# A change to a kernel

A Trainium2 kernel in raw Bass. Each change is traced through the code before it is run; then its result is given, and at the end why.

## The inputs

From the reference program:

~~~python
D_MODEL = 1024
BATCH = 1
SEQ = 256
DEPTH = 2
GRID_W = 64
CTX_LEN = 256
N_MIXERS = 2
MIXER_ATTN = 0
MIXER_POOL = 1
N_HEADS = 8
HEAD_DIM = 64
V_DIM = 2 * HEAD_DIM
QK_WIDTH = N_HEADS * 2 * HEAD_DIM
V_WIDTH = N_HEADS * V_DIM
ROPE_BASE = 10000.0
ROPE_PAIRS_PER_AXIS = HEAD_DIM // 4
POOL_WINDOWS = (2, 4, 8, 16)
N_POOL_GROUPS = len(POOL_WINDOWS)
POOL_GROUP = D_MODEL // N_POOL_GROUPS
D_FF = -(-8 * D_MODEL // (3 * 256)) * 256
Q_BLOCK = 128
ALPHA = (2.0 * DEPTH) ** 0.25
BETA = (8.0 * DEPTH) ** -0.25
LN_EPS = 1e-5
N_MOD = 6
N_ATTN_LAYERS = (DEPTH + 1) // 2
N_POOL_LAYERS = DEPTH // 2
DEPTH_2 = 1
NORM_EPS = 1e-6
REL_BUCKETS = 32
REL_MAX_DIST = 2048
A_HEADS = 8
A_IDX_HEADS = 4
A_IDX_DIM = 64
A_TOPK_MAX = 256
B_HEADS = 8
B_KV_HEADS = 2
B_GROUP = B_HEADS // B_KV_HEADS
B_CMP_LEN = 32
B_CMP_STRIDE = 16
B_SEL_LEN = 64
B_SEL_TOPK_MAX = 16
B_WINDOW = 512
B_Q_BLOCK = 64
C_GROUPS = ((128, 1), (512, 4), (2048, 16))
C_HEADS_PER_GROUP = 4
C_PAD = 2048
def setup_inputs(seed=0):
    out = dict(first_inputs(seed))
    for name, value in second_inputs(seed + 1).items():
        if name != "x":
            out[name + "_2"] = value
    return out
def setup_inputs(seed=0):
    import zlib
    import numpy as np
    out = dict(_drawn_inputs(seed))
    spreads = {}
    factors = {'b_mod': 4.26,
     'attn_lambda': 8.0,
     'attn_subln_g': 22.889,
     'pool_scale': 20.444,
     'qk_norm_g_2': 3.462}
    for name, (base, spread) in spreads.items():
        noise = np.random.default_rng([zlib.crc32(name.encode()), seed]).standard_normal(out[name].shape)
        drawn = base * np.exp(spread * noise) if base else spread * noise
        out[name] = jnp.asarray(drawn.astype(out[name].dtype))
    for name, factor in factors.items():
        out[name] = (out[name] * factor).astype(out[name].dtype)
    return out
~~~

## The kernel

This version passes the check below. Parts that the changes do not touch are left out, as marked.

~~~python
from contextlib import ExitStack
import numpy as np
import concourse.bass as bass
from concourse import mybir
F32 = mybir.dt.float32
F32R = mybir.dt.float32r
ALU = mybir.AluOpType
ACT = mybir.ActivationFunctionType
AX = mybir.AxisListType.X
P = 128
SEQ = 256
TT = SEQ // P
D = 1024
KC = D // P
NB = 512
PK = 4
HEADS = 8
HD = 64
# ... lines 19 to 21 left out
RMS_EPS = 1e-6
# ... lines 23 to 35 left out
Z_BLOCKS = [(512, 964), (1476, 1860), (1860, 2268), (964, 1476), (2268, 2780),
# ... lines 37 to 39 left out
N_CMP = (SEQ - CMP_LEN) // CMP_STRIDE + 1
C_GROUPS = ((128, 1), (512, 4), (2048, 16))
BUCKETS, MAX_DIST = 32, 2048
REL_HEADS = 28
# ... lines 44 to 46 left out
SS_AQ, SS_AK, SS_BQ, SS_KS, SS_KW, SS_CQ, SS_CK, SS_N = 0, 8, 9, 17, 19, 21, 33, 45
# ... lines 48 to 96 left out
        lo, hi = np.clip(t - w // 2, 0, SEQ), np.clip(t + w - w // 2, 0, SEQ)
# ... lines 98 to 103 left out
def w_panels(a):
    out = []
    def add(key, w, kg, chunks, lo, hi, at=None):
        at = kg * PK if at is None else at
        src = w[at * P:(at + chunks) * P, lo:hi].rearrange("(c p) n -> p c n", p=P)
        out.append((key, [(src, 0, hi - lo)], chunks, hi - lo))
    def ffn(name, w_in, w_out):
        for nb in range(FNB):
            for kg in range(2):
                rows = w_in[kg * PK * P:(kg + 1) * PK * P, :]
                parts = [(rows[:, h * D_FF + nb * 256:h * D_FF + nb * 256 + 256]
# ... lines 115 to 122 stand in the diff
        for nb in range(2):
            add(("wo", nb, kg), a["attn_w_o"][0], kg, PK, nb * NB, nb * NB + NB)
    ffn("ffn0", a["ffn_w_in"][0], a["ffn_w_out"][0])
    out.append((("pool", 0, 0), [(a["pool_w"][0].rearrange("g (c p) n -> p (g c) n", p=P), 0, 256)], 8, 256))
    ffn("ffn1", a["ffn_w_in"][1], a["ffn_w_out"][1])
    w_in = a["w_in_2"][0]
    for nb, (lo, hi) in enumerate(Z_BLOCKS[:Z_BESIDE]):
        for kg in range(2):
# ... lines 131 to 135 left out
    for kind, nb, br, kg in DENSE:
        key = dense_key(kind, nb, br) + (kg,)
# ... lines 138 to 144 left out
    for kg in range(2):
        for nb in range(2):
# ... lines 147 to 149 left out
def build(nc, a, out, scratch):
    panels = w_panels(a)
    panel_at = {key: i for i, (key, *_) in enumerate(panels)}
    with ExitStack() as ctx:
        def sb(name, cols, parts=P):
            return ctx.enter_context(nc.sbuf_tensor(name, [parts, cols], F32))
        def sem(name):
            return ctx.enter_context(nc.semaphore(name))
        def v3(ap, a_):
            return ap.rearrange("p (a b) -> p a b", a=a_)
        def parts(name, cols_, stack=ctx):
            return [stack.enter_context(nc.sbuf_tensor(f"{name}_{x}", [P, cols_], F32R)) for x in ("hi", "lo")]
# ... lines 162 to 165 left out
        with ExitStack() as shared:
            ff_parts = parts("ff", FC * SEQ, shared)
            shared.enter_context(nc.sbuf_tensor("between", [P, 12288 - 2 * FC * SEQ], F32))
            hc_lo = shared.enter_context(nc.sbuf_tensor("hc_lo", [P, KC * 2 * SEQ], F32R))
        with ExitStack() as shared:
            shared.enter_context(nc.sbuf_tensor("under_features", [P, TT * ZW], F32))
# ... lines 172 to 177 left out
        x_tok = sb("x_tok", TT * D)[:].rearrange("p (t n) -> p t n", t=TT)
        y_tok = sb("y_tok", TT * D)[:].rearrange("p (t n) -> p t n", t=TT)
# ... lines 180 to 194 left out
        small = sb("small", 368)
# ... lines 196 to 207 left out
        hT = [v3(p_[:], KC) for p_ in h_parts]
# ... lines 209 to 227 left out
        bias = v3(aux[:, 0:REL_HEADS * SEQ], REL_HEADS)
# ... lines 229 to 257 left out
        banks_raw = ctx.enter_context(nc.psum_tensor("bank", [P, 8 * NB], F32))
        psum = [banks_raw[:, NB * i:NB * i + NB] for i in range(8)]
        filled = [sem(f"bank_filled{i}") for i in range(8)]
        emptied = [sem(f"bank_emptied{i}") for i in range(8)]
        w_landed = [sem(f"w_landed{i}") for i in range(RING)]
        w_used = sem("w_used")
        w_hi, w_lo, w_lo_mix, h_hi = sem("w_hi_by_act"), sem("w_lo_by_dve"), sem("mix_lo_by_pool"), sem("h_hi_done")
        mod_landed = [sem(f"mod_landed{i}") for i in range(MODS)]
        mod_acc = sem("mod_acc")
        x_landed, ctx_landed, c_landed = sem("x_landed"), sem("ctx_landed"), sem("c_landed")
        table_landed, cols_landed, lam_landed = sem("table_landed"), sem("cols_landed"), sem("lam_landed")
        turn_landed, late_tokens = sem("rope_turn_landed"), sem("late_tokens_low")
        ln_landed, g_landed = sem("ln_landed"), {2: sem("g1_bias_landed"), 5: sem("g2_bias_landed")}
        lam_sum, lam_exp, gates_done = sem("lam_sum"), sem("lam_exp"), sem("gates_done")
        pair_hi = sem("pair_out_hi")
        rows_landed, poolm_landed, psc_landed = sem("rows_landed"), sem("pool_m_landed"), sem("pscale_landed")
        srow_done, srow_stored, bias_landed = sem("srow_done"), sem("srow_stored"), sem("bias_landed")
        consts_done, csil_done = sem("consts_done"), sem("csil_done")
        dve_step = sem("dve_step")
        rope_done, x_done, g1_used, g2_used, ln_used = (
            sem("rope_done"), sem("x_done"), sem("g1_used"), sem("g2_used"), sem("ln_rows_used"))
# ... lines 279 to 285 stand in the diff
        rel_used, l_done, exp2_done, p_done = (
            sem("rel_used"), sem("logits_done"), sem("exp2_done"), sem("p_done"))
        cmp_l_done, cmp_exp_done, cmp_p_done, spread_done, v_spread_done = (
            sem("cmp_logits_done"), sem("cmp_exp_done"), sem("cmp_p_done"), sem("spread_done"), sem("v_spread_done"))
        out_stored = sem("out_stored")
# ... lines 291 to 306 left out
        block = ctx.enter_context(nc.Block())
# ... lines 308 to 318 left out
        def wait_emptied(eng, key):
            b, n = where[key]
            eng.wait_ge(emptied[b], n)
# ... lines 322 to 329 left out
        def raw_panel(i):
            _, _, chunks, width = panels[i]
            return ring[i % RING][:, 0:chunks * width].rearrange("p (c n) -> p c n", c=chunks)
        def panel_part(i, x):
            _, _, chunks, width = panels[i]
# ... lines 335 to 350 left out
            def split_to(i):
                while nxt[0] <= min(i, len(panels) - 1):
                    if nxt[0] in ordinal:
                        one(nxt[0])
                    nxt[0] += 1
# ... lines 356 to 358 left out
        def last_panel(stage, nb):
            return max(i for i, (key, *_) in enumerate(panels) if key[:2] == (stage, nb))
# ... lines 361 to 370 left out
        def mod_half_panel(eng, m):
# ... lines 372 to 377 left out
            rows = a["w_mod"][l, :, comp * D:(comp + 1) * D].rearrange("(p j) n -> p j n", j=KC)
            eng.dma_start(modhalf[m % MODS], rows[:, j0:j0 + KC // 2, :]).then_inc(mod_landed[m % MODS], 16)
        def mod_is_row(comp):
            return comp in (2, 5, 6, 7, 8, 11)
        HALF_AT = {("ffn0", nb): m for nb, m in ((0, 8), (1, 9), (3, 10), (4, 11), (6, 12), (7, 13), (9, 14))}
# ... lines 383 to 389 stand in the diff
        NMIN, SUM0, SUM1, MIXED, HEAD = 176, 128, 144, 160, 184
        PAIRS = {"A": 4, "B": 4, "C": 2}
        UNITS2 = [(kind, qt, pr) for kind in "BCA" for qt in range(TT) for pr in range(PAIRS[kind])]
        SEGS = {"A": 1, "B": 2, "C": 3}
        O_BLOCK = {"A": 0, "B": 8, "C": 16}
        pieces = [panel + (tt,) for panel in DENSE for tt in range(TT)]
# ... lines 396 to 458 left out
        def _(pe):
# ... lines 460 to 469 left out
            def fills(ins, key):
                ins.then_inc(filled[where[key][0]], 1)
            def panel(key):
                i = panel_at[key]
                assert i == next_panel[0], key
                next_panel[0] += 1
                if i not in ordinal:
                    wait_landed(pe, i)
                    return [raw_panel(i)]
                wait_hi(pe, i)
                wait_lo(pe, i)
                return [panel_part(i, 0), panel_part(i, 1)]
            def mm(o, l, r, start, stop, **kw):
                return nc.tensor.matmul(o, l, r, start=start, stop=stop, **kw)
            def product(o, ls, rs_, start, stop, **kw):
                pairs = [(0, 0)] if len(ls) == 1 else [(0, 0), (0, 1), (1, 0)]
                for n, (x, y) in enumerate(pairs):
                    ins = mm(o, ls[x], rs_[y], start and n == 0, stop and n == len(pairs) - 1, **kw)
                return ins
            def release(key, ins, filled_key=None):
                if filled_key is None:
                    ins.then_inc(w_used, 1)
                    released[0] += 1
                    done[panel_at[key]] = (w_used, released[0])
                else:
                    b, n = where[filled_key]
                    done[panel_at[key]] = (filled[b], n)
            def gemm(stage, lhs, tts, nb, width, groups, inputs=lambda c: (), pool="gemm"):
# ... lines 498 to 520 stand in the diff
                            bank = psum[where[(stage, nb, tt)][0]]
                            for c in range(lo, hi):
# ... lines 523 to 532 stand in the diff
                        mod_sums(sums[kg])
            def transposes(key, sources, pool="gemm"):
                bank = take(key, pool)
# ... lines 536 to 538 left out
                fills(ins, key)
# ... lines 540 to 552 left out
            def mod_sums(comp):
                pe.wait_ge(mod_acc, 2 * turn_of[comp] + 2)
                if mod_is_row(comp):
                    for half in range(2):
                        bank = take(("mod", comp, half), "misc")
                        fills(mm(bank[:, :], ones[:, :], modacc[:, half, :], True, True), ("mod", comp, half))
                else:
                    bank = take(("mod", comp, 0), "misc")
                    for j in range(KC):
                        ins = mm(bank[:, j:j + 1], modacc_raw[:, j * P:(j + 1) * P], ones[:, 0:1], True, True)
# ... lines 563 to 570 stand in the diff
                        ins = nc.tensor.transpose(bank[:, tt * P:(tt + 1) * P], y_tok[:, tt, ch * P:(ch + 1) * P], ident)
                        if tt == TT - 1:
                            fills(ins, (stage, ch))
            def token_tile(x, c, tt):
                return [x_[:, c, tt * P:(tt + 1) * P] for x_ in x]
            def ffn(name):
                for nb in range(FNB):
# ... lines 578 to 595 stand in the diff
                gemm_by_tile(name + "_out", lambda tt, c: token_tile(ffT, c, tt), OUT_GROUPS,
                             lambda c: ((name, "u", c // 2),), {2: 8, 5: 10} if name == "ffn0" else {})
# ... lines 598 to 757 left out
            def wo(nb, kg, tt):
# ... lines 759 to 807 left out
            for nb in range(2):
                for tt in range(TT):
                    bank = take(("poolw", nb, tt))
                    for g in (2 * nb, 2 * nb + 1):
                        for c in range(2):
                            ins = mm(bank[:, (g % 2) * 256:(g % 2) * 256 + 256],
                                     pooledT[:, 2 * g + c, tt * P:(tt + 1) * P], w[:, 2 * g + c, :],
# ... lines 815 to 823 stand in the diff
                key = dense_key(kind, nb, br)
                if tt == 0:
                    dense_w[key] = panel(key + (kg,))
                if kg == 0:
                    take(key + (tt,), pool)
                width = Z_BLOCKS[nb][1] - Z_BLOCKS[nb][0] if kind == "z" else NB
                bank = psum[where[key + (tt,)][0]][:, 0:width]
                chunks = 2 if (kind, br) == ("branch", 2) else PK
                last = kind == "branch" or kg == 1
# ... lines 833 to 845 left out
            def scores2(u, pool):
# ... lines 847 to 849 left out
                banks = [take(("S2", u, i), pool) for i in range(4 if kind == "C" else 2)]
# ... lines 851 to 893 left out
            def cmp_scores():
                wait_emptied(pe, "kcT")
                banks = [take(("cmpS", half), "cmp") for half in range(2)]
# ... lines 897 to 968 left out
            for nb, (lo, hi) in enumerate(Z_BLOCKS[:Z_BESIDE]):
                gemm("z", lambda tt, c: token_tile(hT, c, tt), range(TT), nb, hi - lo, HALVES,
                     inputs=lambda c: (("z_h", c),), pool="z")
# ... lines 972 to 1008 left out
            def mixed_transposes(half):
                pe.wait_ge(mix_done, half + 1)
                for ch in range(PK * half, PK * half + PK):
                    transposes(("mixed", ch), [y_tok[:, tt, ch * P:(ch + 1) * P] for tt in range(TT)], "mixed")
            mixed_transposes(0)
# ... lines 1014 to 1020 stand in the diff
        def _(act):
            def split_hi(i):
                wait_hi_free(act, i)
                wait_landed(act, i)
                nc.scalar.activation(panel_part(i, 0), raw_panel(i), ACT.Copy).then_inc(w_hi, 1)
# ... lines 1026 to 1032 stand in the diff
            def shifted(shift, scale):
                return lambda ch: dict(bias=modcol[:, shift, ch:ch + 1], scale=modcol[:, scale, ch:ch + 1])
            def row_load(dst, src, sem_):
                act.dma_start(dst, src.partition_broadcast(P)).then_inc(sem_, 16)
            def bias_row(dst, l, comp, sem_):
                row_load(dst, a["b_mod"][l, comp * D:(comp + 1) * D], sem_)
# ... lines 1039 to 1047 left out
            act.dma_start(lam_in, a["attn_lambda"][0].partition_broadcast(P)).then_inc(lam_landed, 16)
            act.dma_start(big[:, 11776:12160], a["const_turn"]).then_inc(turn_landed, 16)
            act.wait_ge(c_landed, 32)
# ... lines 1051 to 1056 stand in the diff
                for part, slot in ((CONTEXT, 2), (LATENT, 0)):
                    kw = shifted(slot, slot + 1)(ch)
                    if ch % 2 == 0:
                        nc.scalar.activation(whole[:, ch, part], bank[:, part], ACT.Identity, **kw)
                    ins = nc.scalar.activation(hcT[0][:, ch, part], bank[:, part], ACT.Identity, **kw)
# ... lines 1062 to 1081 left out
            def query_copy(pr):
                empties(nc.scalar.activation(qT[:, 2 * pr:2 * pr + 2, :], v3(result(act, ("Q", pr))[:, :], 2), ACT.Copy,
                                             scale=-HD ** -0.5), ("Q", pr))
# ... lines 1085 to 1087 left out
            def exps(u):
# ... lines 1089 to 1094 left out
                if u in (8, 9):
                    act.wait_ge(var_done, u - 7)
                for m, dst in enumerate((prob[u % 8], tmp[:, u % 2, :])):
                    o = NMIN + 2 * (u % 4) + m
                    s = (SUM0, SUM1)[m] + u
                    empties(nc.scalar.activation(dst, result(act, ("S", u, m))[:, :], ACT.Exp,
                                                 bias=small[:, o:o + 1], scale=-1.0, accum_out=small[:, s:s + 1]),
# ... lines 1102 to 1104 left out
            def squares(g):
                bank = result(act, ("O", g))
                act.wait_ge(probs_done, 8 * (g // 2) + 8)
                nc.scalar.activation(tmp[:, g % 2, :], bank[:, :], ACT.Square).then_inc(sq_done, 1)
            def o_highs(hg):
                for pr in (2 * hg, 2 * hg + 1):
                    nc.scalar.activation(hT[0][:, 2 * pr:2 * pr + 2, :], v3(result(act, ("oT", pr))[:, :], 2), ACT.Copy,
                                         scale=cols[:, COL_SUB:COL_SUB + 1]).then_inc(h_hi, 1)
            def scores_out(hg):
                first = panel_at[("qkv", 4 + hg, 0)]
# ... lines 1115 to 1170 left out
            o_highs(1)
            for comp in range(2):
# ... lines 1173 to 1178 stand in the diff
            def ffn(name):
                for nb in range(FNB):
                    split_to(last_panel(name + "_in", nb) + 2)
# ... lines 1182 to 1185 left out
                    if name == "ffn1" and nb == 2:
                        ln_load(3)
                    bank = result(act, (name, "g", nb))
# ... lines 1189 to 1194 stand in the diff
            for ch in range(KC):
                empties(nc.scalar.activation(pooledT[:, ch, :], result(act, ("pl", ch))[:, 0:SEQ], ACT.Copy),
                        ("pl", ch))
            split_to(last_panel("pool", 0) + 2)
# ... lines 1199 to 1214 stand in the diff
                    src = v3(result(act, ("ft", b0))[:, 0:n * SEQ], n)
                    if b0 in FT_GAIN:
                        g = COL_QK + FT_GAIN[b0]
                        ins = nc.scalar.activation(ft[:, b0:b0 + n, :], src, ACT.Copy, scale=cols[:, g:g + 1])
                    else:
                        ins = nc.scalar.activation(ft[:, b0:b0 + n, :], src, ACT.Copy)
# ... lines 1221 to 1229 left out
            def z_tile(nb, tt):
# ... lines 1231 to 1233 left out
                if nb < len(Z_SQUARES):
# ... lines 1235 to 1237 left out
                    ins = nc.scalar.activation(z_sq[:, tt, 0:heads * HD], bank[:, at:at + heads * HD], ACT.Square,
                                               scale=rms_z[:, tt:tt + 1])
                empties(ins, ("z", nb, tt))
            def z_out(nb):
                if nb == 0:
                    act.wait_ge(rstd_done, ROOTS_BEFORE_Z)
# ... lines 1244 to 1253 left out
            def dense_out(piece):
# ... lines 1255 to 1257 left out
                if kind == "mix" and kg == 1:
                    at = MIX_Z[nb, br]
                    empties(nc.scalar.activation(z[:, tt, at:at + NB], result(act, ("mix", (nb, br), tt))[:, :], ACT.Tanh,
                                                 scale=rms_half[:, tt:tt + 1]), ("mix", (nb, br), tt))
# ... lines 1262 to 1264 left out
            def exps2(u):
# ... lines 1266 to 1269 left out
                n, width = (4, nk) if kind == "B" else (2, SEGS[kind] * nk)
                for i in range(n):
                    part = logits_of(u)[:, i * width:(i + 1) * width]
                    ins = nc.scalar.activation(part, part, ACT.Exp, bias=small[:, o + i:o + i + 1], scale=-1.0,
                                               accum_out=small[:, o + 4 + i:o + 5 + i])
                ins.then_inc(exp2_done, 1)
            def pair_out(u):
                key, at = out_group(u)
                if at == 3:
# ... lines 1279 to 1281 left out
                    nc.scalar.activation(dst, src, ACT.Copy, scale=0.5).then_inc(pair_hi, 1)
# ... lines 1283 to 1331 left out
            highs("mixed", hT[0], ACT.Copy, chunks=range(PK))
            for piece in DENSE_END[2:]:
# ... lines 1334 to 1340 stand in the diff
        @block.vector
        def _(dve):
            steps = [0]
            V = nc.vector
            def step(ins):
                ins.then_inc(dve_step, 1)
                steps[0] += 1
            def settle():
                dve.wait_ge(dve_step, steps[0])
            def split_lo(i):
                if not lo_by_pool[i]:
                    wait_hi(dve, i)
                    V.tensor_tensor(panel_part(i, 1), raw_panel(i), panel_part(i, 0).bitcast(F32), ALU.subtract)\
# ... lines 1354 to 1356 left out
            def lows(stage, dst, shift=None, scale=None, chunks=range(KC)):
                for ch in chunks:
                    bank = result(dve, (stage, ch))
# ... lines 1360 to 1366 stand in the diff
                    if shift is not None:
                        ins = V.tensor_tensor(dst[1][:, ch, :], full, hi, ALU.subtract)
                    elif scale is not None:
                        ins = V.scalar_tensor_tensor(dst[1][:, ch, :], bank[:, 0:SEQ], scale(ch), hi,
                                                     ALU.mult, ALU.subtract)
                    else:
                        ins = V.tensor_tensor(dst[1][:, ch, :], bank[:, 0:SEQ], hi, ALU.subtract)
# ... lines 1374 to 1435 left out
            def mod_product(m, js=range(KC // 2)):
                if js[0] == 0:
                    dve.wait_ge(mod_landed[m % MODS], 16 * (N_FIRST // MODS + m // MODS + 1))
                    if m == 0:
                        for n in (2, 3):
                            result(dve, ("modcol", n))
                    elif m % 2 == 0:
                        comp = COMPS[m // 2 - 1]
                        result(dve, ("mod", comp, 1 if mod_is_row(comp) else 0))
                w = modhalf[m % MODS]
                for j in js:
                    jj = (m % 2) * (KC // 2) + j
                    c = cs[:, 2 * jj:2 * jj + 1]
                    if jj == 0:
                        ins = V.tensor_scalar(modacc_raw[:, :], w[:, j, :], c, None, ALU.mult)
                    else:
                        settle()
                        if j == 0:
                            dve.wait_ge(mod_acc, m)
                        ins = V.scalar_tensor_tensor(modacc_raw[:, :], w[:, j, :], c, modacc_raw[:, :], ALU.mult, ALU.add)
                    if j < KC // 2 - 1:
                        step(ins)
                    else:
                        ins.then_inc(mod_acc, 1)
# ... lines 1460 to 1536 left out
            rstds, xns = [0], [0]
            def inverse_root():
                rstds[0] += 1
                dve.wait_ge(rstd_done, rstds[0])
            def head_var(g):
# ... lines 1542 to 1548 left out
                V.scalar_tensor_tensor(small[:, 40:44], ssq, 1.0 / P, eps, ALU.mult, ALU.add).then_inc(var_done, 1)
# ... lines 1550 to 1564 left out
            def maxima_and_mixes(hg):
                first = panel_at[("qkv", 4 + hg, 0)]
# ... lines 1567 to 1616 left out
            def residual_piece(stage, gate, nb, tt):
                sl = slice(nb * NB, nb * NB + NB)
                y = y_tok[:, tt, sl]
                empties(V.tensor_tensor(y, result(dve, (stage, nb, tt))[:, :], gate[:, sl], ALU.mult), (stage, nb, tt))
                wait_emptied(dve, (stage, nb, tt))
                step(V.scalar_tensor_tensor(y, x_tok[:, tt, sl], ALPHA, y, ALU.mult, ALU.add))
                settle()
                step(V.bn_stats(small[:, 100 + 12 * tt + 6 * nb:106 + 12 * tt + 6 * nb], y))
            def tile_stats(tt):
# ... lines 1626 to 1653 stand in the diff
                split_to(last + 2)
                lows(stage, hT, shift, scale, range(PK, KC))
            def affine(dst, tt, gain_row, bias_row):
# ... lines 1657 to 1667 stand in the diff
                    if signal is None:
                        step(ins)
                    else:
                        ins.then_inc(signal, 1)
                settle()
                V.memset(small[:, 47:48], 0.0).then_inc(ln_used, 1)
            def fold_norm(slot, l):
                shift, scale = modcol[:, slot, :], modcol[:, slot + 1, :]
# ... lines 1676 to 1683 left out
            def fold_rows(half, t):
                sl = slice(half * NB, half * NB + NB)
                shift, scale = mod_rows[:, 0, sl], mod_rows[:, 1, sl]
# ... lines 1687 to 1693 left out
            def ffn(name):
                for nb in range(FNB):
# ... lines 1696 to 1711 left out
                    if (name, nb) in HALF_AT:
                        mod_product(HALF_AT[(name, nb)], range(KC // 4))
            fold_norm(4, 0)
            residual_stats("wo", g1row, g1_used, last_panel("wo", 1))
            lows_and_splits("ffn0_h", last_panel("wo", 1), mod_col(4), mod_col(5))
# ... lines 1717 to 1741 stand in the diff
                                            ALU.subtract, ALU.mult))
                settle()
            def pool_input(tt):
                hx = hx_tok[:, tt, :]
                V.scalar_tensor_tensor(hx, hx, rstd(tt), mod_rows[:, 0, :], ALU.mult, ALU.add).then_inc(hx_done, 1)
            split_to(last_panel("ffn0_out", 1))
# ... lines 1748 to 1767 left out
            residual_stats("poolw", g1row, g1_used, last_panel("pool", 0) + 1)
            lows_and_splits("ffn1_h", last_panel("pool", 0), mod_col(6), mod_col(7))
            x_from_normalised(2)
            ffn("ffn1")
            g1 = cols[:, COL_N1:COL_N1 + KC]
            step(V.tensor_tensor(ln_cols[:, 4, :], ln_cols[:, 4, :], g1, ALU.mult))
            step(V.tensor_tensor(ln_cols[:, 5, :], ln_cols[:, 5, :], g1, ALU.mult))
# ... lines 1775 to 1796 stand in the diff
                wait_emptied(dve, ("z", nb, 1))
            def head_sums(nb):
# ... lines 1799 to 1802 left out
            def mean_squares(nb, part):
                lo, hi = SS_PARTS[part]
                dve.wait_ge(z_sq_used, nb + 1)
                V.tensor_scalar(ss[:, :, lo:hi], ss[:, :, lo:hi], 1.0 / HD, RMS_EPS, ALU.mult, ALU.add)\
                    .then_inc(var_done, 1)
# ... lines 1808 to 1844 left out
            def compressed():
# ... lines 1846 to 1855 left out
                V.tensor_scalar(small[:, 24:26], small[:, 20:22], 1.0 / HD, RMS_EPS, ALU.mult, ALU.add)\
                    .then_inc(var_done, 1)
# ... lines 1858 to 1875 left out
            def compressed_scores():
                for half in range(2):
                    src = result(dve, ("cmpS", half))[:, 0:P].rearrange("p (t h n) -> p t h n", t=TT, h=4)
                    scale = rs[:, :, SS_BQ + half:SS_BQ + 8:2].unsqueeze(3).broadcast_to([P, TT, 4, N_CMP])
                    empties(V.tensor_tensor(cmp_heads[:, :, half::2, 0:N_CMP], src[:, :, :, 0:N_CMP], scale, ALU.mult),
                            ("cmpS", half))
            def compressed_logits():
# ... lines 1883 to 1891 left out
                V.tensor_tensor(cmp_heads, cmp_heads, over_cmp(c_max), ALU.subtract).then_inc(cmp_l_done, 1)
# ... lines 1893 to 2013 left out
            def weigh(u):
# ... lines 2015 to 2018 left out
                n, width = (4, nk) if kind == "B" else (2, SEGS[kind] * nk)
# ... lines 2020 to 2026 left out
                for i in range(n):
                    part = L[:, i * width:(i + 1) * width]
                    ins = V.tensor_scalar(part, part, f[:, i:i + 1], None, ALU.mult, ALU.add,
                                          accum_out=small[:, 58 + i:59 + i])
# ... lines 2031 to 2122 left out
            lows("mixed", hT, chunks=range(PK, KC))
            def residual(stage, nb, tt):
                x = x_tok[:, tt, nb * NB:nb * NB + NB]
                empties(V.tensor_tensor(x, x, result(dve, (stage, nb, tt))[:, :], ALU.add), (stage, nb, tt))
                wait_emptied(dve, (stage, nb, tt))
            last = last_panel("w_out", 1)
# ... lines 2129 to 2143 stand in the diff
            for nb in range(2):
                for tt in range(TT):
                    residual("ffn2_out", nb, tt)
        @block.gpsimd
        def _(pool):
# ... lines 2149 to 2157 left out
            def inverse_root(src, dst, exponent):
                roots[0] += 1
                pool.wait_ge(var_done, roots[0])
                nc.gpsimd.tensor_tensor(dst, src, exponent, ALU.pow).then_inc(rstd_done, 1)
            def head_roots(part):
                roots[0] += 1
                pool.wait_ge(var_done, roots[0])
# ... lines 2165 to 2170 left out
                ins.then_inc(rstd_done, 1)
# ... lines 2172 to 2189 left out
        @block.sync
        def _(sp):
            def row_load(dst, src, sem_):
                sp.dma_start(dst, src.partition_broadcast(P)).then_inc(sem_, 16)
            mod_first_panel(sp, 0)
            mod_first_panel(sp, 1)
# ... lines 2196 to 2202 stand in the diff
                if i == 2:
                    mod_first_panel(sp, 2)
# ... lines 2205 to 2217 left out
            for nb in range(2):
                for tt in range(TT):
                    wait_emptied(sp, ("ffn2_out", nb, tt))
                    half = slice(nb * NB, nb * NB + NB)
                    sp.dma_start(out[0, tt * P:(tt + 1) * P, half], x_tok[:, tt, half]).then_inc(out_stored, 16)
# ... lines 2223 to 2239 left out
~~~

## The check

Each version is built for the chip and then run in the instruction-level simulator with its race detector on. The run must end, and the outputs must be finite and agree with the reference within bounds. A version can fail by a data race, a semaphore race, a deadlock, NaN or inf, wrong values, a read of memory that it has not written, or a refusal by the build. The simulator fills memory that was never written with NaN and refuses most reads of bytes that still belong to an earlier tile. The race detector takes semaphore waits and drains, with what follows from them, as order. Queue order serves between TensorE's matmuls and transposes, except in the row-tile case below; on another engine it does not order a compute instruction's write after an earlier compute instruction's read, whatever the distance. It also counts as data races, when nothing orders them, two engines on one PSUM bank and 32-partition quadrant, reads included; two matmuls from different row tiles of one tiling mode into one bank and quadrant; and two Pool instructions in which different Q7 cores both read or both write the same 16 partitions, the cores being counted from each operand's start partition. A wait on an engine's compute instruction covers its earlier compute instructions. Most reads of SBUF or PSUM bytes last written under another tensor's name are refused, padding included.

## Change 1, to the kernel above

~~~diff
--- before.py
+++ after.py
@@ -115,8 +115,11 @@
                           .rearrange("(c p) n -> p c n", p=P), h * 256, 256) for h in range(2)]
                 out.append(((name + "_in", nb, kg), parts, PK, 512))
         for kg, (lo, hi) in enumerate(OUT_GROUPS):
-            for nb in range(2):
-                add((name + "_out", nb, kg), w_out, kg, hi - lo, nb * NB, nb * NB + NB, lo)
+            if hi - lo <= PK // 2:
+                add((name + "_out", 0, kg), w_out, kg, hi - lo, 0, 2 * NB, lo)
+            else:
+                for nb in range(2):
+                    add((name + "_out", nb, kg), w_out, kg, hi - lo, nb * NB, nb * NB + NB, lo)
     for nb, kg in QKV_ORDER:
         add(("qkv", nb, kg), a["attn_w_qkv"][0], kg, PK, nb * NB, nb * NB + NB)
     for kg in range(2):
@@ -279,7 +282,7 @@
         var_done, rstd_done = sem("var_done"), sem("rstd_done")
         nmax_done, probs_done, o_done = sem("nmax_done"), sem("probs_done"), sem("o_done")
         sq_done, hx_done, mix_done = sem("sq_done"), sem("hx_done"), sem("mix_done")
-        ssq_done = sem("x_squares_done")
+        ssq_done, y_centred, xn_first = sem("x_squares_done"), sem("y_centred_by_act"), sem("xn_first_tile")
         xn_done, dup_done, k_normed = sem("xn_done"), sem("dup_done"), sem("k_normed")
         z_sq_used = sem("z_squares_used")
         xc_done, ckd_done = sem("xc_done"), sem("ckd_done")
@@ -383,7 +386,8 @@
         HALF_AT.update({("ffn1", 1): 18, ("ffn1", 2): 19})
         COMP_AT = {("ffn0", 0): 9, ("ffn0", 3): 5, ("ffn0", 6): 6, ("ffn0", 9): 7, ("ffn1", 4): 11}
         N_SMALL_LOADS = len(small_loads)
-        ROOTS_BEFORE_Z = 13
+        ROOTS_BEFORE_TILES, ROOTS_BEFORE_Z = 4, 13
+        neg_mean = small[:, 28:29]
         UNITS0 = [(hg, qt, j) for hg in range(2) for qt in range(TT) for j in range(4)]
         def probs_turned(u):
             return aT[:, u % 2, :] if u < 10 else prob[(u - 2) % 8]
@@ -498,23 +502,33 @@
                 banks = {tt: take((stage, nb, tt), pool) for tt in tts}
                 last = groups[-1][1] - 1
                 for kg, (lo, hi) in enumerate(groups):
+                    w = panel((stage, nb, kg))
                     if nb == 0:
-                        for key in inputs(hi - 1):
-                            wait_emptied(pe, key)
-                    w = panel((stage, nb, kg))
-                    for tt in tts:
                         for c in range(lo, hi):
-                            ins = product(banks[tt][:, 0:width], lhs(tt, c), [x[:, c - lo, :] for x in w],
-                                          c == 0, c == last)
-                        if hi - 1 == last:
-                            fills(ins, (stage, nb, tt))
+                            for key in inputs(c):
+                                wait_emptied(pe, key)
+                            for tt in tts:
+                                ins = product(banks[tt][:, 0:width], lhs(tt, c), [x[:, c - lo, :] for x in w],
+                                              c == 0, c == last)
+                                if c == last:
+                                    fills(ins, (stage, nb, tt))
+                    else:
+                        for tt in tts:
+                            for c in range(lo, hi):
+                                ins = product(banks[tt][:, 0:width], lhs(tt, c), [x[:, c - lo, :] for x in w],
+                                              c == 0, c == last)
+                            if hi - 1 == last:
+                                fills(ins, (stage, nb, tt))
                     release((stage, nb, kg), ins, (stage, nb, tts[-1]) if hi - 1 == last else None)
             def gemm_by_tile(stage, lhs, groups, inputs, sums={}, pool="gemm", early=None):
                 last = groups[-1][1] - 1
                 for kg, (lo, hi) in enumerate(groups):
                     final = hi - 1 == last
+                    both = (stage, 1, kg) not in panel_at
                     for nb in range(2):
-                        w = panel((stage, nb, kg))
+                        if nb == 0 or not both:
+                            w = panel((stage, nb, kg))
+                        cut = slice(nb * NB, nb * NB + NB) if both else slice(0, NB)
                         for tt in range(TT):
                             if kg == 0:
                                 take((stage, nb, tt), pool)
@@ -523,10 +537,11 @@
                                 if nb == 0 and tt == 0:
                                     for key in inputs(c):
                                         wait_emptied(pe, key)
-                                ins = product(bank, lhs(tt, c), [x[:, c - lo, :] for x in w], c == 0, c == last)
+                                ins = product(bank, lhs(tt, c), [x[:, c - lo, cut] for x in w], c == 0, c == last)
                             if final:
                                 fills(ins, (stage, nb, tt))
-                        release((stage, nb, kg), ins, (stage, nb, TT - 1) if final else None)
+                        if nb == 1 or not both:
+                            release((stage, 0 if both else nb, kg), ins, (stage, nb, TT - 1) if final else None)
                         if early is not None and (kg, nb) == (0, 0):
                             early()
                     if kg in sums:
@@ -563,8 +578,9 @@
                     fills(ins, ("mod", comp, 0))
             def x_transposes_by_tile(stage, version):
                 for tt in range(TT):
-                    pe.wait_ge(xn_done, version + tt + 1)
                     for ch in range(KC):
+                        if ch % PK == 0:
+                            pe.wait_ge(*((xn_done, 2 * version + 1 + ch // PK) if tt else (xn_first, version + 1)))
                         if tt == 0:
                             take((stage, ch), "gemm" if ch < 6 else "misc")
                         bank = psum[where[(stage, ch)][0]]
@@ -578,18 +594,26 @@
                     banks = [take((name, "g", nb)), take((name, "u", nb))]
                     for kg in range(2):
                         w = panel((name + "_in", nb, kg))
-                        for half in range(2):
-                            for s in range(2):
-                                for c in range(PK):
-                                    if nb == 0 and half == 0 and s == 0:
-                                        wait_emptied(pe, (name + "_h", kg * PK + c))
-                                    lo = half * 256 + s * P
-                                    ins = product(banks[half][:, s * 256:s * 256 + 256],
-                                                  [x[:, c, lo:lo + P] for x in w],
-                                                  [x[:, kg * PK + c, :] for x in hT], kg == 0 and c == 0 and s == 0,
-                                                  kg == 1 and c == PK - 1, skip_group_check=True)
-                            if kg == 1:
-                                fills(ins, (name, "gu"[half], nb))
+                        def block(half, s, c):
+                            lo = half * 256 + s * P
+                            return product(banks[half][:, s * 256:s * 256 + 256], [x[:, c, lo:lo + P] for x in w],
+                                           [x[:, kg * PK + c, :] for x in hT], kg == 0 and c == 0 and s == 0,
+                                           kg == 1 and c == PK - 1, skip_group_check=True)
+                        if (nb, kg) == (0, 0):
+                            for c in range(PK):
+                                wait_emptied(pe, (name + "_h", c))
+                                for half in range(2):
+                                    for s in range(2):
+                                        ins = block(half, s, c)
+                        else:
+                            for half in range(2):
+                                for s in range(2):
+                                    for c in range(PK):
+                                        if nb == 0 and half == 0 and s == 0:
+                                            wait_emptied(pe, (name + "_h", kg * PK + c))
+                                        ins = block(half, s, c)
+                                if kg == 1:
+                                    fills(ins, (name, "gu"[half], nb))
                         release((name + "_in", nb, kg), ins, (name, "u", nb) if kg == 1 else None)
                     if (name, nb) in COMP_AT:
                         mod_sums(COMP_AT[(name, nb)])
@@ -815,9 +839,9 @@
                                      c == 0, c == 1)
                     fills(ins, ("poolw", nb, tt))
             release(("pool", 0, 0), ins, ("poolw", 1, TT - 1))
-            x_transposes_by_tile("ffn1_h", 2)
+            x_transposes_by_tile("ffn1_h", 1)
             ffn("ffn1")
-            x_transposes_by_tile("z_h", 4)
+            x_transposes_by_tile("z_h", 2)
             dense_w = {}
             def dense_piece(piece, pool):
                 kind, nb, br, kg, tt = piece
@@ -1014,7 +1038,7 @@
             dense_piece(DENSE_END[-1], "mixA")
             gemm_by_tile("w_out", lambda tt, c: token_tile(hT, c, tt), HALVES, lambda c: (("mixed", c),), pool="mixA",
                          early=lambda: mixed_transposes(1))
-            x_transposes_by_tile("ffn2_h", 6)
+            x_transposes_by_tile("ffn2_h", 3)
             ffn("ffn2")
             assert next_panel[0] == len(panels)
         @block.scalar
@@ -1026,7 +1050,7 @@
             split_to = splitter(split_hi)
             def highs(stage, dst, func, kw=lambda ch: {}, chunks=range(KC)):
                 for ch in chunks:
-                    if func == ACT.Identity and ch % 2 == 0:
+                    if func == ACT.Identity and ch % 2:
                         nc.scalar.activation(lat_whole[:, ch, :], result(act, (stage, ch))[:, 0:SEQ], func, **kw(ch))
                     nc.scalar.activation(dst[:, ch, :], result(act, (stage, ch))[:, 0:SEQ], func, **kw(ch))\
                         .then_inc(h_hi, 1)
@@ -1051,6 +1075,14 @@
             nc.scalar.activation(cs[:, 0:16].rearrange("p (j c) -> p c j", c=2), cs_in, ACT.Silu).then_inc(csil_done, 1)
             act.wait_ge(lam_sum, 1)
             nc.scalar.activation(lam[:, 2:4], lam[:, 0:2], ACT.Exp).then_inc(lam_exp, 1)
+            centred = [0]
+            def normalise_first(n):
+                act.wait_ge(rstd_done, ROOTS_BEFORE_TILES + 2 * n + 1)
+                y = y_tok[:, 0, :]
+                nc.scalar.activation(y, y, ACT.Identity, bias=neg_mean).then_inc(y_centred, 1)
+                centred[0] += 1
+                act.wait_ge(y_centred, centred[0])
+                nc.scalar.activation(y, y, ACT.Copy, scale=small[:, 32:33]).then_inc(xn_first, 1)
             CONTEXT, LATENT = slice(0, SEQ), slice(SEQ, 2 * SEQ)
             def high_tokens(ch):
                 bank = result(act, ("pre", ch))
@@ -1173,6 +1205,8 @@
                 bias_row(mod_rows[:, comp, :], 1, comp, rows_landed)
             act.dma_start(pool_m, a["const_pool"].rearrange("p (a b) -> p a b", a=TT * 4)).then_inc(poolm_landed, 16)
             row_load(pscale, a["pool_scale"][0], psc_landed)
+            split_to(last_panel("wo", 1) + 1)
+            normalise_first(0)
             split_to(last_panel("wo", 1) + 2)
             def gain(col):
                 return lambda ch: dict(scale=cols[:, col + ch:col + ch + 1])
@@ -1189,6 +1223,9 @@
                     if nb >= 2:
                         wait_emptied(act, (name, "u", nb - 2))
                     empties(nc.scalar.activation(tmp[:, nb % 2, :], bank[:, :], ACT.Silu), (name, "g", nb))
+                split_to(last_panel(name + "_out", 1) + 1)
+                if name == "ffn1":
+                    normalise_first(3)
                 split_to(last_panel(name + "_out", 1) + 2)
             highs("ffn0_h", hT[0], ACT.Identity, shifted(4, 5))
             ffn("ffn0")
@@ -1199,16 +1236,16 @@
             act.wait_ge(g2_used, 1)
             bias_row(g2row, 1, 5, g_landed[5])
             ln_load(2)
+            normalise_first(2)
             highs("ffn1_h", hT[0], ACT.Identity, shifted(6, 7))
             ffn("ffn1")
-            def sum_squares(n):
-                for tt in range(TT):
-                    act.wait_ge(x_done, n + tt + 1)
-                    nc.scalar.activation(y_tok[:, tt, :], x_tok[:, tt, :], ACT.Square,
-                                         accum_out=small[:, 20 + tt:21 + tt]).then_inc(ssq_done, 1)
             highs("z_h", hT[0], ACT.Identity, lambda ch: dict(bias=ln_cols[:, 5, ch:ch + 1],
                                                               scale=ln_cols[:, 4, ch:ch + 1]))
-            sum_squares(0)
+            split_to(last_panel("z", 0) + 1)
+            for tt in range(TT):
+                act.wait_ge(x_done, tt + 1)
+                nc.scalar.activation(y_tok[:, tt, :], x_tok[:, tt, :], ACT.Square,
+                                     accum_out=small[:, 20 + tt:21 + tt]).then_inc(ssq_done, 1)
             def features(*firsts):
                 for b0 in firsts:
                     n = 1 if b0 in (4, 7) else 2
@@ -1334,7 +1371,12 @@
                 next_high(piece)
             highs("mixed", hT[0], ACT.Copy, chunks=range(PK, KC))
             split_to(last_panel("w_out", 1) + 1)
-            sum_squares(TT)
+            for nb in range(2):
+                for tt in range(TT):
+                    wait_emptied(act, ("w_out", nb, tt))
+                    half = slice(nb * NB, nb * NB + NB)
+                    nc.scalar.activation(y_tok[:, tt, half], x_tok[:, tt, half], ACT.Square,
+                                         accum_out=small[:, 20 + 2 * nb + tt:21 + 2 * nb + tt]).then_inc(ssq_done, 1)
             split_to(last_panel("w_out", 1) + 2)
             highs("ffn2_h", hT[0], ACT.Copy, gain(COL_N2))
             ffn("ffn2")
@@ -1360,7 +1402,7 @@
                     highs[0] += 1
                     dve.wait_ge(h_hi, highs[0])
                     full = lat_whole[:, ch, :]
-                    if shift is not None and ch % 2:
+                    if shift is not None and ch % 2 == 0:
                         step(V.tensor_scalar(full, bank[:, 0:SEQ], scale(ch), shift(ch), ALU.mult, ALU.add))
                         settle()
                     hi = dst[0][:, ch, :].bitcast(F32)
@@ -1626,28 +1668,32 @@
                 settle()
                 step(V.bn_aggr(small[:, 124 + 2 * tt:126 + 2 * tt], small[:, 100 + 12 * tt:112 + 12 * tt]))
                 settle()
+                if tt == 0:
+                    step(V.tensor_scalar(neg_mean, mean(0), -1.0, None, ALU.mult))
+                    settle()
                 V.tensor_scalar(small[:, 24 + tt:25 + tt], small[:, 125 + 2 * tt:126 + 2 * tt], LN_EPS, None, ALU.add)\
                     .then_inc(var_done, 1)
             def residual_stats(stage, gate, used, last):
                 split_to(last)
                 residual_piece(stage, gate, 0, 0)
                 residual_piece(stage, gate, 0, 1)
-                split_to(last + 1)
                 residual_piece(stage, gate, 1, 0)
                 tile_stats(0)
                 residual_piece(stage, gate, 1, 1)
                 tile_stats(1)
                 V.memset(small[:, 47:48], 0.0).then_inc(used, 1)
-                for tt in range(TT):
-                    inverse_root()
-                    normalise(tt)
+                inverse_root()
+                inverse_root()
+                normalise_second()
+                split_to(last + 1)
             def mean(tt):
                 return small[:, 124 + 2 * tt:125 + 2 * tt]
             def rstd(tt):
                 return small[:, 32 + tt:33 + tt]
-            def normalise(tt):
-                V.tensor_scalar(y_tok[:, tt, :], y_tok[:, tt, :], mean(tt), rstd(tt),
-                                ALU.subtract, ALU.mult).then_inc(xn_done, 1)
+            def normalise_second():
+                for half in range(2):
+                    y = y_tok[:, 1, half * NB:half * NB + NB]
+                    V.tensor_scalar(y, y, mean(1), rstd(1), ALU.subtract, ALU.mult).then_inc(xn_done, 1)
                 xns[0] += 1
             def lows_and_splits(stage, last, shift, scale):
                 lows(stage, hT, shift, scale, range(PK))
@@ -1657,11 +1703,14 @@
                 step(V.scalar_tensor_tensor(dst, y_tok[:, tt, :], mean(tt), gain_row, ALU.subtract, ALU.mult))
                 settle()
                 return V.scalar_tensor_tensor(dst, dst, rstd(tt), bias_row, ALU.mult, ALU.add)
-            def x_from_normalised(ln, signal=None):
-                dve.wait_ge(xn_done, xns[0])
+            def x_from_normalised(ln, signal=None, between=None):
+                dve.wait_ge(xn_first, xns[0])
+                dve.wait_ge(xn_done, 2 * xns[0])
                 dve.wait_ge(ln_landed, 32 * (ln + 1))
                 for tt in range(TT):
                     step(V.tensor_tensor(x_tok[:, tt, :], y_tok[:, tt, :], ln_rows[:, 0, :], ALU.mult))
+                if between is not None:
+                    between()
                 for tt in range(TT):
                     settle()
                     ins = V.tensor_tensor(x_tok[:, tt, :], x_tok[:, tt, :], ln_rows[:, 1, :], ALU.add)
@@ -1717,25 +1766,25 @@
             x_from_normalised(0)
             ffn("ffn0")
             first = panel_at[("ffn0_out", 0, 0)]
+            split_to(first + 1)
+            mod_product(15, range(2))
             split_to(first + 2)
-            mod_product(15, range(2))
-            split_to(first + 3)
             mod_product(15, range(2, 4))
             for half in range(2):
-                split_to(first + 4 + half)
+                split_to(first + 3 + half)
                 step(fold_rows(half, tmp[:, 0, :]))
                 settle()
-            split_to(first + 6)
+            split_to(first + 5)
             mod_finish(8)
             wait_mod(8)
             dve.wait_ge(psc_landed, 16)
             step(V.tensor_tensor(g1row, g1row, pscale, ALU.mult))
             mod_product(16, range(2))
+            split_to(first + 6)
+            mod_product(16, range(2, 4))
             split_to(first + 7)
-            mod_product(16, range(2, 4))
+            mod_product(17, range(2))
             split_to(first + 8)
-            mod_product(17, range(2))
-            split_to(first + 9)
             mod_product(17, range(2, 4))
             def pool_gain(tt):
                 step(V.scalar_tensor_tensor(hx_tok[:, tt, :], y_tok[:, tt, :], mean(tt), mod_rows[:, 1, :],
@@ -1775,22 +1824,28 @@
             residual_stats("ffn1_out", g2row, g2_used, last_panel("ffn1_out", 1))
             lows_and_splits("z_h", last_panel("ffn1_out", 1), lambda ch: ln_cols[:, 5, ch:ch + 1],
                             lambda ch: ln_cols[:, 4, ch:ch + 1])
-            x_from_normalised(3, x_done)
+            x_from_normalised(3, x_done, lambda: split_to(last_panel("z", 0) + 1))
             def mean_square(n):
                 dve.wait_ge(ssq_done, n)
                 V.tensor_scalar(small[:, 24:26], small[:, 20:22], 1.0 / D, RMS_EPS, ALU.mult, ALU.add)\
                     .then_inc(var_done, 1)
                 inverse_root()
-            split_to(last_panel("z", 0) + 1)
             mean_square(TT)
             step(V.tensor_scalar(rms_half, rms_z, 0.5, None, ALU.mult))
-            def rms_mean(n, tt):
-                dve.wait_ge(ssq_done, n + tt + 1)
-                V.tensor_scalar(small[:, 24 + tt:25 + tt], small[:, 20 + tt:21 + tt], 1.0 / D, RMS_EPS, ALU.mult, ALU.add)\
-                    .then_inc(var_done, 1)
+            def rms_first_half(tt):
+                dve.wait_ge(ssq_done, TT + tt + 1)
+                step(V.tensor_scalar(small[:, 26 + tt:27 + tt], small[:, 20 + tt:21 + tt], 1.0 / D, RMS_EPS,
+                                     ALU.mult, ALU.add))
+            def rms_mean(tt):
+                dve.wait_ge(ssq_done, 2 * TT + tt + 1)
+                settle()
+                V.scalar_tensor_tensor(small[:, 24 + tt:25 + tt], small[:, 22 + tt:23 + tt], 1.0 / D,
+                                       small[:, 26 + tt:27 + tt], ALU.mult, ALU.add).then_inc(var_done, 1)
             def rms_tile(tt):
                 inverse_root()
-                V.tensor_scalar(y_tok[:, tt, :], x_tok[:, tt, :], rstd(tt), None, ALU.mult).then_inc(xn_done, 1)
+                for sl in (slice(0, NB), slice(NB, D)) if tt else (slice(0, D),):
+                    V.tensor_scalar(y_tok[:, tt, sl], x_tok[:, tt, sl], rstd(tt), None, ALU.mult)\
+                        .then_inc(xn_done if tt else xn_first, 1)
             def after_block(nb):
                 split_to(z_ahead(nb))
                 wait_emptied(dve, ("z", nb, 0))
@@ -2129,15 +2184,15 @@
             split_to(last)
             residual("w_out", 0, 0)
             residual("w_out", 0, 1)
+            rms_first_half(0)
+            rms_first_half(1)
+            residual("w_out", 1, 0)
+            rms_mean(0)
+            residual("w_out", 1, 1)
+            rms_tile(0)
+            rms_mean(1)
+            rms_tile(1)
             split_to(last + 1)
-            for tt in range(TT):
-                residual("w_out", 1, tt)
-                V.memset(small[:, 47:48], 0.0).then_inc(x_done, 1)
-                if tt == 0:
-                    rms_mean(TT, 0)
-            rms_tile(0)
-            rms_mean(TT, 1)
-            rms_tile(1)
             lows_and_splits("ffn2_h", last, None, gain(COL_N2))
             ffn("ffn2")
             split_to(last_panel("ffn2_out", 1))
@@ -2196,7 +2251,7 @@
             sp.dma_start(x_tok, a["x"][0].rearrange("(t p) d -> p t d", p=P)).then_inc(x_landed, 16)
             sp.dma_start(y_tok, a["ctx"][0].rearrange("(t p) d -> p t d", p=P)).then_inc(ctx_landed, 16)
             halves_before = {RING: [0], 5: [1], 6: [2], 7: [3], 10: [4, 5], 11: [6], 12: [7], 15: [8], 17: [9], 24: [10],
-                             26: [11], 30: [12], 32: [13], 36: [14], 38: [15], 42: [16], 44: [17], 49: [18], 51: [19]}
+                             26: [11], 30: [12], 32: [13], 36: [14], 38: [15], 41: [16], 43: [17], 48: [18], 50: [19]}
             for i, (key, srcs, chunks, width) in enumerate(panels):
                 for m in halves_before.get(i, []):
                     mod_half_panel(sp, m)
~~~

### Trace

1. Hunks in order.
- `w_panels`: an `_out` group of at most 2 chunks becomes one panel, width 1024, key nb 0.
- Semaphores `y_centred` and `xn_first` are added. `ROOTS_BEFORE_TILES` = 4 and `neg_mean` = small[28] are added.
- PE `gemm`: for nb 0 the loop runs chunk first, then tile, with waits per chunk.
- `gemm_by_tile`: a shared panel is sliced by `cut`.
- `x_transposes_by_tile`: new waits, versions 0, 1, 2, 3.
- PE `ffn`: chunk-outer for (nb, kg) = (0, 0).
- ACT: parity of `lat_whole` flips; `normalise_first` is added; z squares come after a split; `w_out` squares are taken by half.
- DVE: parity, `tile_stats`, `residual_stats`, `normalise_second`, `x_from_normalised`, split indices, rms code.
- SP: `halves_before` shifts from 42 onward.

2. Panel indices. D_FF = 2816, so FC = 22. The `sums` key 5 implies six groups. `OUT_GROUPS` is left out. 22 chunks in six groups of at most 4 fits one group of 2, and 42→41 with 38 kept fits that group being first. QKV takes 0..11, wo 12..15, ffn0_in 16..37, and ffn0_out was 38..49, now 38..48. Pool is 49 and ffn1_in starts at 50. The half-load entries 41, 43, 48, 50 are the old ones minus one. The merged panel holds 2·1024 = 2048 columns, equal to 4·512, so its ring slot is unchanged.

3. Does the panel bookkeeping hold? At kg 0, `both` is true. nb 0 calls `panel((stage, 0, 0))`; nb 1 reuses `w` with `cut` = 512:1024. Release occurs at nb 1 under key nb 0, once. At kg 1 both keys exist and `cut` is 0:512. For `w_out` both keys exist at every kg. `last_panel(stage, 1)` still finds the final group, given the small group first.

4. Could PE and DVE deadlock at `mod_sums(8)` after kg 2? PE needs panels first..first+4 and `mod_acc` 16. DVE completes m = 15 after `split_to(first + 2)`, and `mod_finish(8)` follows `split_to(first + 5)`, past first+4. Product 16 uses a load issued before panel 41, product 17 one issued before 43 and consumed after `split_to(first + 7)` = 45. Even with two mod buffers, load 17 needs product 15, due at split 40; load 18 at 48 needs 16, due at 44; load 19 at 50 needs 17, due at 46. No cycle appears.

5. `gemm`, nb 0: c = 0 starts bank tt0, then bank tt1; c = 7 stops and fills both. Different banks hold the two open groups, so no `first_mm` disturbs the other. The last instruction is tile tts[-1], which is the release's filled key. Each chunk's own `wait_emptied` precedes its read.

6. PE `ffn` (0, 0): does `start` at half 1 destroy something? For c = 0 the order is g/s0 with start, g/s1, u/s0 with start, u/s1. The Trainium skill's PSUM page says `first_mm` clears the bits of the bank, and a later matmul without it overwrites where they are clear. Each s1 follows its bank's only start, so it overwrites at c = 0 and adds at c = 1..3. kg 1 adds and fills. The local name `block` shadows only inside `ffn`.

7. Root counts. Four head roots, then wo 5, 6; ffn0_out 7, 8; poolw 9, 10; ffn1_out 11, 12; `mean_square` 13, equal to `ROOTS_BEFORE_Z`. `normalise_first(n)` for n = 0, 2, 3 waits for 5, 9, 11. The pool input uses `mean`/`rstd` on raw y, so n = 1 has no normalise; lines 1748 to 1767 are left out.

8. ACT tile 0. `tile_stats(0)` settles `bn_aggr`, writes `neg_mean`, settles, and only then raises `var_done`; Pool raises `rstd_done`; ACT waits. So y, `neg_mean` and small[32] are all ordered. Identity with bias gives y − mean; ACT waits on `y_centred` 1, 2, 3 before the in-place Copy scaled by small[32]. That closes the same-engine read-after-write. Rewrites of small[28] and small[32] come after `dve.wait_ge(xn_first, xns[0])`, so ACT's reads are finished.

9. Wait counts. `xn_first` reaches 1, 2, 3 from ACT and 4 from DVE's `rms_tile(0)`; PE waits for version+1 = 1..4. DVE has already waited for 3 before adding the fourth, so the increments of two engines are ordered. `xn_done` gains 2 per version: 2, 4, 6, 8. PE waits 1, 2 for version 0 and 7, 8 for version 3, matching halves 0:512 and 512:1024, chunks 0..3 and 4..7.

10. Does deferring DVE's `split_to(last + 1)` stall anything? The residual pieces need only panels to `last`, split beforehand. ACT makes the high part of last+1 before `normalise_first`, needing slots that PE frees without DVE's later work. DVE's low of last+1 comes after both roots. For z, ACT's split of z(1,0) may need PE past z(0,0); z(0,0) and z(0,1) were split in `lows_and_splits`. DVE's `between` then waits on that high, and `settle()` still guards the additions.

11. Parity. ACT now writes `lat_whole` for odd ch before the `h_hi` increment; DVE computes even ch after `dve.wait_ge(h_hi, …)` and settles. Producers stay complementary. Reuse passes through new transposes that wait on DVE. The `whole` path in `high_tokens` is a different function and keeps its parity; its low half is left out.

12. `w_out` squares: could ACT overwrite y_tok while PE transposes mixed chunks 4..7? `early()` runs after (kg, nb) = (0, 0), and `w_out` (0, tt) fills at kg 1. ACT waits for emptied, which DVE raises on the x write after that fill. Both the y_tok overwrite and the x read are ordered.

13. `ssq_done` continues from 2: (0,0) 3, (0,1) 4, (1,0) 5, (1,1) 6. `rms_first_half` waits 3, 4 and `rms_mean` waits 5, 6, reading columns 20, 21 and 22, 23. The epsilon enters once, in the first half. `settle()` precedes the read of 26, 27. `rms_tile(0)` overwrites y_tok tile 0 after 5, so after both its squares; tile 1 after 6. The removed `x_done` increments fed only the removed `sum_squares(TT)` among printed lines.

14. Columns 22, 23 and 26..28 of `small`: other owners would sit in left-out lines; printed uses (20:22, 24:26, 32:34, 40:44, 47) do not overlap them while live. `Identity` with a pointer bias and `Copy` with a pointer scale, as here, both in SBUF, are legal. The semaphore total cannot be formed, and two more is small growth.

15. Weighing: no printed line fails. The riskiest access is ACT's in-place rewrite of y_tok tile 0, closed by `rstd_done`, `y_centred`, and DVE's and PE's waits on `xn_first`. Residual risk lies in hidden owners of small[28] and hidden panel arithmetic. The forecast is a pass.

Verdict before the run: it passes the check (chance of passing: 86 in 100).

### Result

The version passed the check. It also gave the right result on a Trainium2 chip.

## Why change 1 passed

A near version failed with a semaphore race:

~~~text
SemaphoreRace: DVE (I-9494) increments semaphore 167:xn_done from 1 to 2 and is not ordered after PE (I-1303)'s wait for it >= 1, which can be met by Activation (I-7990) (incremented it to 1) and also by this update: on hardware the wait may pass after either.
~~~

From that version to this one:

~~~diff
--- before.py
+++ after.py
@@ -283,5 +283,5 @@
         nmax_done, probs_done, o_done = sem("nmax_done"), sem("probs_done"), sem("o_done")
         sq_done, hx_done, mix_done = sem("sq_done"), sem("hx_done"), sem("mix_done")
-        ssq_done, y_centred = sem("x_squares_done"), sem("y_centred_by_act")
+        ssq_done, y_centred, xn_first = sem("x_squares_done"), sem("y_centred_by_act"), sem("xn_first_tile")
         xn_done, dup_done, k_normed = sem("xn_done"), sem("dup_done"), sem("k_normed")
         z_sq_used = sem("z_squares_used")
@@ -581,5 +581,5 @@
                     for ch in range(KC):
                         if ch % PK == 0:
-                            pe.wait_ge(xn_done, version + 1 + (1 + ch // PK if tt else 0))
+                            pe.wait_ge(*((xn_done, 2 * version + 1 + ch // PK) if tt else (xn_first, version + 1)))
                         if tt == 0:
                             take((stage, ch), "gemm" if ch < 6 else "misc")
@@ -840,7 +840,7 @@
                     fills(ins, ("poolw", nb, tt))
             release(("pool", 0, 0), ins, ("poolw", 1, TT - 1))
-            x_transposes_by_tile("ffn1_h", 3)
+            x_transposes_by_tile("ffn1_h", 1)
             ffn("ffn1")
-            x_transposes_by_tile("z_h", 6)
+            x_transposes_by_tile("z_h", 2)
             dense_w = {}
             def dense_piece(piece, pool):
@@ -1039,5 +1039,5 @@
             gemm_by_tile("w_out", lambda tt, c: token_tile(hT, c, tt), HALVES, lambda c: (("mixed", c),), pool="mixA",
                          early=lambda: mixed_transposes(1))
-            x_transposes_by_tile("ffn2_h", 9)
+            x_transposes_by_tile("ffn2_h", 3)
             ffn("ffn2")
             assert next_panel[0] == len(panels)
@@ -1083,5 +1083,5 @@
                 centred[0] += 1
                 act.wait_ge(y_centred, centred[0])
-                nc.scalar.activation(y, y, ACT.Copy, scale=small[:, 32:33]).then_inc(xn_done, 1)
+                nc.scalar.activation(y, y, ACT.Copy, scale=small[:, 32:33]).then_inc(xn_first, 1)
             CONTEXT, LATENT = slice(0, SEQ), slice(SEQ, 2 * SEQ)
             def high_tokens(ch):
@@ -1695,5 +1695,5 @@
                     y = y_tok[:, 1, half * NB:half * NB + NB]
                     V.tensor_scalar(y, y, mean(1), rstd(1), ALU.subtract, ALU.mult).then_inc(xn_done, 1)
-                xns[0] += 3
+                xns[0] += 1
             def lows_and_splits(stage, last, shift, scale):
                 lows(stage, hT, shift, scale, range(PK))
@@ -1705,5 +1705,6 @@
                 return V.scalar_tensor_tensor(dst, dst, rstd(tt), bias_row, ALU.mult, ALU.add)
             def x_from_normalised(ln, signal=None, between=None):
-                dve.wait_ge(xn_done, xns[0])
+                dve.wait_ge(xn_first, xns[0])
+                dve.wait_ge(xn_done, 2 * xns[0])
                 dve.wait_ge(ln_landed, 32 * (ln + 1))
                 for tt in range(TT):
@@ -1844,5 +1845,6 @@
                 inverse_root()
                 for sl in (slice(0, NB), slice(NB, D)) if tt else (slice(0, D),):
-                    V.tensor_scalar(y_tok[:, tt, sl], x_tok[:, tt, sl], rstd(tt), None, ALU.mult).then_inc(xn_done, 1)
+                    V.tensor_scalar(y_tok[:, tt, sl], x_tok[:, tt, sl], rstd(tt), None, ALU.mult)\
+                        .then_inc(xn_done if tt else xn_first, 1)
             def after_block(nb):
                 split_to(z_ahead(nb))
~~~

The easiest place to break is the order between the new ACT pass over `y_tok` tile 0 and the DVE pass over tile 1. Both are released by roots, and nothing orders one after the other. PE must know which tile is ready.

In the near version both engines incremented `xn_done`, and PE waited for `version + 1` before tile 0. The message shows the pair: Activation took it to 1, DVE (`normalise_second`, likely) took it to 2, and PE's wait for >= 1 could be met by either. PE could then transpose a tile 0 that ACT had not finished (that outcome on a chip: not run).

The passing version gives ACT `.then_inc(xn_first, 1)` and keeps `xn_done` for DVE. PE chooses by tile: `(xn_done, 2 * version + 1 + ch // PK) if tt else (xn_first, version + 1)`. The fourth `xn_first` increment comes from DVE in `rms_tile(0)`. It is ordered because `dve.wait_ge(xn_first, xns[0])` has already waited for 3.

The deciding rule behind the message: an increment that a wait does not count, but by which the wait can also be met in place of one that it counts, must be ordered after that wait or after the increments that the wait counts.

The trace in hindsight. The forecast was right. Step 9 decided it: `xn_first` has one ACT increment for each of versions 0 to 2 and a fourth from DVE behind a wait for 3, while `xn_done` gains 2 per version, with PE waiting 1, 2 up to 7, 8. Step 8 closes the other half, through `y_centred` and the root wait.

One detail of step 10 is false: DVE does not split z(0,0) in `lows_and_splits`. The `split_to(last + 1)` that now ends `residual_stats` takes it, and `lows_and_splits` takes z(0,1) with `split_to(last + 2)`. Both still come before `between`, so the step's conclusion stands.

Steps 2, 4, 7, 10 and 14 rested partly on left-out lines: `OUT_GROUPS`, the number of mod buffers, the pool path, the ring's slot waits and the other owners of `small`. The pass settles for the checker the doubts about deadlock and about columns 22, 23 and 26 to 28. The right result on the chip was observed separately.

To carry over. When work on one buffer is split between two engines, check each shared counter: if increments from both engines are unordered and a wait can be met by either, the wait does not say which part is ready. A later increment by the other engine is safe where that engine has first waited for the earlier counts.
